# A change to a kernel

A Trainium2 kernel in raw Bass. Each change is traced through the code before it is run; then its result is given, and at the end why.

## The inputs

From the reference program:

~~~python
D_MODEL = 1024
BATCH = 1
SEQ = 1024
DEPTH = 1
MEM_LEN = 256
EXPAND = 2
D_MIX = EXPAND * D_MODEL
GLA_HEADS = 4
GLA_HEAD_K = 128
GLA_HEAD_V = 256
GLA_KEY_WIDTH = GLA_HEADS * GLA_HEAD_K
GLA_VAL_WIDTH = GLA_HEADS * GLA_HEAD_V
GLA_LOWRANK = 16
GLA_GATE_TAU = 16.0
HGRN_HEADS = 4
HGRN_HEAD_DIM = 128
HGRN_WIDTH = HGRN_HEADS * HGRN_HEAD_DIM
LB_FLOOR = 1e-30
XATTN_HEADS = 4
XATTN_HEAD_DIM = 128
XATTN_WIDTH = XATTN_HEADS * XATTN_HEAD_DIM
SPLIT_SIZES = (GLA_KEY_WIDTH, GLA_KEY_WIDTH, GLA_VAL_WIDTH, GLA_LOWRANK,
               HGRN_WIDTH, HGRN_WIDTH, HGRN_WIDTH,
               XATTN_WIDTH,
               D_MIX)
D_IN_PROJ = 6160
CHUNK = 16
NORM_EPS = 1e-6
PLE_DIM = 256
CHUNK_2 = 128
A_GROUPS = 8
A_GROUP_DIM = D_MODEL // A_GROUPS
A_WIDTH = A_GROUPS * A_GROUP_DIM
B_HEADS = 8
B_QK_DIM = 64
B_V_DIM = 2 * B_QK_DIM
B_QK_WIDTH = B_HEADS * 2 * B_QK_DIM
B_WIDTH = B_HEADS * B_V_DIM
Q_BLOCK = 128
ROPE_THETA = 10000.0
LN_EPS = 1e-5
RMS_EPS = 1e-5
def setup_inputs(seed=0):
    out = dict(first_inputs(seed))
    for name, value in second_inputs(seed + 1).items():
        if name != "x":
            out[name + "_2"] = value
    return out
def setup_inputs(seed=0):
    import zlib
    import numpy as np
    out = dict(_drawn_inputs(seed))
    spreads = {}
    factors = {'gla_b_gate': 3.449,
     'a_ln_g_2': 35.718,
     'a_ln_b_2': 64.0,
     'a_b_s_2': 8.0,
     'b_lam_q1_2': 3.693,
     'b_lam_k1_2': 8.0,
     'b_lam_q2_2': 64.0,
     'b_lam_k2_2': 64.0,
     'b_subln_g_2': 8.0}
    for name, (base, spread) in spreads.items():
        noise = np.random.default_rng([zlib.crc32(name.encode()), seed]).standard_normal(out[name].shape)
        drawn = base * np.exp(spread * noise) if base else spread * noise
        out[name] = __import__('jax').numpy.asarray(drawn.astype(out[name].dtype))
    for name, factor in factors.items():
        out[name] = (out[name] * factor).astype(out[name].dtype)
    return out
~~~

## The kernel

This version passes the check below. Parts that the changes do not touch are left out, as marked.

~~~python
from contextlib import ExitStack
import concourse.bass as bass
import concourse.mybir as mybir
import numpy as np
F32 = mybir.dt.float32
F32R = mybir.dt.float32r
I32 = mybir.dt.int32
ACT = mybir.ActivationFunctionType
ALU = mybir.AluOpType
AX = mybir.AxisListType
P = 128
TOK = 1024
D = 1024
KT = D // P
NT = TOK // P
HALF = 512
CB = 256
SLOTS = 4
MEM = 256
MT = MEM // P
# ... lines 21 to 24 left out
HEADS = 4
LEVELS = 7
CH = HALF // P
# ... lines 28 to 40 left out
Q1, K1, HQ, HF, XQ, GATE = 0, 512, 1024, 1536, 2048, 2560
# ... lines 42 to 45 left out
NORM, MEMN, GLAB, HLB, GLAN, HGN, XAN, SUBG, E1, E2, ROOT = 0, 8, 16, 20, 24, 26, 27, 28, 29, 30, 31
def build(nc, I, out):
    def dram(name, shape):
        return nc.dram_tensor(name, shape, F32, kind="Internal").ap()
    feat1 = dram("feat1", [ROWS1, TOK])
# ... lines 51 to 55 left out
    mixT = dram("mixT", [2 * D, TOK])
# ... lines 57 to 59 left out
    ybT = dram("ybT", [D, TOK])
    prodB = dram("prodB", [D, TOK])
    ctx = ExitStack()
    with ctx:
        def sb(name, shape, dt=F32, where=ctx):
            return where.enter_context(nc.sbuf_tensor(name, shape, dt))
        def sem(name):
            return ctx.enter_context(nc.semaphore(name))
        ident = sb("ident", [P, P])
        causal = sb("causal", [P, P])
        cols = sb("cols", [P, 32])
        lbc = sb("lbc", [P, 8, HEADS])
        lst = sb("lst", [P, NT, 16])
        small = sb("small", [P, 64])
        at_hi = sb("at_hi", [P, KT, TOK], F32R)
        at_lo = sb("at_lo", [P, KT, TOK], F32R)
# ... lines 76 to 80 left out
            x0 = sb("x0", [P, NT, D], F32, own)
# ... lines 82 to 95 left out
        with ExitStack() as own:
# ... lines 97 to 106 left out
            rkT = sb("rec_kT", [P, 2, P], F32, own)
# ... lines 108 to 123 stand in the diff
                fill = sb("fill", [P, 2, TOK], F32, part)
# ... lines 125 to 130 stand in the diff
                peg = sb("ple_gate", [P, 2, HALF], F32, part)
                mpb = sb("merge_b", [P, 2, HALF], F32, part)
# ... lines 133 to 167 left out
        ps_gemm = [bank(0)[:, 0, :], bank(1)[:, 0, :]]
        ps_a = bank(2, 2)
        ps_b = bank(4, 2)
        ps_6, ps_7 = bank(6)[:, 0, :], bank(7)[:, 0, :]
        ps_fill = [ps_a[:, 0, :], ps_a[:, 1, :], ps_b[:, 0, :], ps_b[:, 1, :]]
        credits = {}
        def credited(name, engine, credit):
            s = sem(name)
            credits.setdefault(engine, []).append((s, credit))
            return s
# ... lines 178 to 183 left out
        tile_done = credited("tile_done", "pe", 8)
        tile_out = credited("tile_out", "act", 2)
# ... lines 186 to 188 left out
        fill_tp = sem("fill_tp")
# ... lines 190 to 195 stand in the diff
            ins.then_inc(step, 1)
            dve.wait_ge(step, dve_steps[0])
        def phase_end(eng, n):
            eng.drain().then_inc(phase, 1)
            eng.wait_ge(phase, 5 * n)
        def root(pool, to, of, eps, sem_, between):
            shape = list(of.shape)
            pool.tensor_tensor(to, of, cols[:, eps:eps + 1].broadcast_to(shape), ALU.add).then_inc(sem_, 1)
            pool.wait_ge(sem_, between)
            pool.tensor_tensor(to, to, cols[:, ROOT:ROOT + 1].broadcast_to(shape), ALU.pow).then_inc(sem_, 1)
        class Segment:
            g, u = 0, 0
            def __init__(self, n, form, func, dest, at, scale=1.0):
                self.n, self.form, self.func, self.dest, self.at, self.scale = n, form, func, dest, at, scale
                self.place(Segment.g, Segment.u, 2, 0)
                Segment.g += n
                Segment.u += n if func is not None else 0
                self.u_end = Segment.u
            def place(self, g, u, stride, it0):
                self.first, self.stride = g, stride
                self.g0, self.u0, self.at0 = g - it0 * stride, u - it0 * stride, self.at - it0 * 2 * CB
        def alternate(segs, it0):
            g, u = segs[0].first, segs[0].u0
            for n, s in enumerate(segs):
                s.place(g + 2 * n, u + 2 * n, 2 * len(segs), it0)
            return segs
        Segment.g = Segment.u = 0
        gemm1 = [
# ... lines 224 to 226 left out
            Segment(2, "F", ACT.Copy, feat1, HQ),
            Segment(6, "T", ACT.Copy, tok1, 0),
# ... lines 229 to 235 stand in the diff
        ]
        def load_pair(sp, pair):
            for b in range(2):
                row = sp.snap(pair * (2 * P) + b * P)
                sp.wait_ge(w_split, pair * 2 + (b + 1))
                sp.dma_start(w_raw[:, b, :, :].rearrange("p k n -> p (k n)"),
                             I["weights"][bass.ds(row, P), :]).then_inc(w_loaded[b], 16)
        def gemm_sp(sp, segs):
            with sp.Fori(segs[0].first // 2 + 1, min((segs[-1].first + segs[-1].n) // 2 + 1, TOTAL_BLOCKS // 2)) as pair:
                load_pair(sp, pair)
# ... lines 246 to 249 left out
        def low_of(pool, segs):
            with pool.Fori(segs[0].first // 2 + 1, min((segs[-1].first + segs[-1].n) // 2 + 1, TOTAL_BLOCKS // 2)) as it:
                for b in range(2):
                    split_low(pool, it, b)
# ... lines 254 to 257 left out
        PARTS = 4
# ... lines 259 to 283 left out
        def gemm_pe(pe, segs):
            for s in segs:
                with pe.Fori(0, s.n // 2) as it:
                    for b in range(2):
                        for i in range(4):
                            for part in range(PARTS):
                                gemm_part(pe, s, it, b, i, part)
# ... lines 291 to 305 left out
        def gemm_act(act, segs):
            for s in segs:
                with act.Fori(0, s.n // 2) as it:
                    for b in range(2):
                        if s.func is not None:
                            for i in range(4):
                                evacuate(act, s, it, b, i)
                        if s is not gemm_last[-1]:
# ... lines 314 to 320 stand in the diff
                for n in range(self.cuts[slot], self.cuts[slot + 1]):
                    pair, b, i, part = n // (8 * PARTS), n // (4 * PARTS) % 2, n // PARTS % 4, n % PARTS
                    gemm_part(pe, self.segs[pair], it, b, i, part)
            def tiles(self, slot):
                return range(self.cuts[slot] // PARTS, self.cuts[slot + 1] // PARTS)
# ... lines 326 to 334 stand in the diff
                        split_low(pool, it * len(self.segs) + (self.segs[0].g0 // 2 + n // 8 + 1), n // 4 % 2)
# ... lines 336 to 341 stand in the diff
            Beside(2, 4, [Segment(4, "F", ACT.Copy, feat2, ZA), Segment(4, "T", ACT.Copy, tok2, PG)], SLOT_SHARES),
            Beside(4, 8, [Segment(8, "F", ACT.Copy, feat2, GA)], SLOT_SHARES),
        )
        gemm_b = [Segment(4, "F", ACT.Copy, prodB, 0)]
        beside_mixing = Beside(0, NT // 4, gemm_b, [1] * 4)
# ... lines 347 to 368 stand in the diff
            sem(n) for n in ("scaled", "mem_tp", "mem_ev", "mem_prod", "mem_out"))
        def p0_sp(sp):
            sp.dma_start(mem_in[:], I["mem"].rearrange("(t p) d -> p t d", p=P)).then_inc(mem_ld, 16)
            for to, of in ((ident, "ident"), (cols, "cols"), (causal, "causal")):
                sp.dma_start(to[:], I[of]).then_inc(consts_in, 16)
# ... lines 374 to 381 stand in the diff
                sp.wait_ge(mem_prod, 2 * n + 2)
                sp.dma_start(w_mem[:, n, :, :].rearrange("p k n -> p (k n)"),
                             I["w_mem"][(n + 2) * P:(n + 3) * P, :]).then_inc(memw_ld[n], 16)
# ... lines 385 to 387 left out
            sp.wait_ge(mem_st, 32)
# ... lines 389 to 395 stand in the diff
                                     scale=D ** -0.5, accum_out=small[:, t:t + 1]).then_inc(ss_done, 1)
            act.wait_ge(consts_in, 48)
            for k in range(KT):
                act.wait_ge(mem_tp, k + 1)
                nc.scalar.activation(mem_t[:, k, :], ps_fill[k % 4][:, 0:MEM], ACT.Copy,
                                     scale=cols[:, MEMN + k:MEMN + k + 1]).then_inc(mem_ev, 1)
            for n in range(2 * KT):
                act.wait_ge(fill_tp, n + 1)
                nc.scalar.activation(at_hi[:, n % KT, n // KT * HALF:(n // KT + 1) * HALF], ps_fill[n % 4], ACT.Copy,
                                     scale=cols[:, NORM + n % KT:NORM + n % KT + 1]).then_inc(fill_hi, 1)
# ... lines 406 to 631 left out
        r_on = credited("r_on", "act", 1)
# ... lines 633 to 638 stand in the diff
        gla = Mixer(2, 1.0 / TAU, feat1[Q1:, :], feat1[K1:, :], 0)
        hgrn = Mixer(1, 1.0, feat1[HQ - HEADS * P:, :], hgk, HEADS * P)
# ... lines 641 to 670 left out
        def p2_sp(sp):
            load_gates(sp, 0, 0)
            sp.dma_start(reset[:], I["reset"].partition_broadcast(P)).then_inc(r_const, 16)
            load_qk(sp, 0, gla, 0)
            load_gates(sp, 0, 1)
            sp.dma_start(lmask[:].rearrange("p l n -> p (l n)"), I["lmask"]).then_inc(r_const, 16)
# ... lines 677 to 680 left out
# ... lines 681 to 686 stand in the diff
                sp.wait_ge(r_Z, head * 8 + 4)
                sp.wait_ge(r_sc, head * 8 + 4)
# ... lines 689 to 694 stand in the diff
            load_gate(sp, head, mixer, 1)
            store_mixed(sp, head, mixer, 0)
            if after:
# ... lines 698 to 701 left out
                load_values(sp, head + 1, after, 1)
            sp.wait_ge(r_mx, head * 8 + (8 + 1))
# ... lines 704 to 709 stand in the diff
        def unit_tokens(u):
            return slice(u * UNIT, (u + 1) * UNIT)
# ... lines 712 to 776 left out
        def head_dve_rec(dve, head, mixer, after):
            w = mixer.nv * P
            for c in range(NT):
# ... lines 780 to 785 left out
                if c < NT - 1:
                    dve.wait_ge(r_kv, head * 7 + (c + 2))
                    dve.wait_ge(r_o, head * 8 + (c + 1 + 8))
                    if c == 0:
                        nc.vector.tensor_copy(rS[:, 0:w], ps_6[:, 0:w]).then_inc(r_S, 1)
                    else:
                        nc.vector.scalar_tensor_tensor(rS[:, 0:w], rS[:, 0:w], rdec[:, c:c + 1], ps_6[:, 0:w],
# ... lines 793 to 798 stand in the diff
# ... lines 799 to 803 left out
            nc.vector.tensor_reduce(rsc[:, c % 2, :], rM[:].rearrange("p l n -> p n l"), AX.X, ALU.add).then_inc(r_R, 1)
# ... lines 805 to 820 left out
        def head_act_rec(act, head, mixer, after):
            w = mixer.nv * P
            for c in range(NT):
# ... lines 824 to 830 left out
                nc.scalar.activation(rjunk[:, 0:w], ps_b[:, 1, 0:w], ACT.Square, scale=w ** -0.5,
                                     accum_out=small[:, c:c + 1]).then_inc(r_ss, 1)
                act.wait_ge(r_rs, head * 16 + (2 * c + 2))
# ... lines 834 to 839 stand in the diff
            nc.scalar.activation(rkT[:, c % 2, :], ps_b[:, 0, 0:P], ACT.Copy).then_inc(r_kTe, 1)
# ... lines 841 to 843 left out
        def head_pe_rec(pe, head, mixer, after):
            w = mixer.nv * P
            for c in range(NT):
                u, tok = c // 2, slice(c % 2 * P, (c % 2 + 1) * P)
# ... lines 848 to 872 left out
        def rec_products(pe, head, c):
            u, tok = c // 2, slice(c % 2 * P, (c % 2 + 1) * P)
# ... lines 875 to 881 left out
            nc.tensor.matmul(ps_a[:, 1, 3 * P:4 * P], rk[:, here], rq[:, here], start=True, stop=True).then_inc(r_sc, 1)
# ... lines 883 to 990 stand in the diff
                    sp.wait_ge(fill_lo, before + k - 1)
                sp.dma_start(fill[:, k % 2, :], src[k * P:(k + 1) * P, :]).then_inc(fill_in[k % 2], 16)
        def fill_high(act, loads):
            for k in range(KT):
                act.wait_ge(fill_in[k % 2], 16 * ((loads + k) // 2 + 1))
                nc.scalar.activation(at_hi[:, k, :], fill[:, k % 2, :], ACT.Copy).then_inc(fill_hi, 1)
        def fill_low(dve, before):
            for k in range(KT):
                dve.wait_ge(fill_hi, before + k + 1)
# ... lines 1000 to 1024 stand in the diff
                                     accum_out=small[:, t:t + 1]).then_inc(n_ss, 1)
            for n in range(2 * KT):
# ... lines 1027 to 1057 stand in the diff
        d_const, d_in, d_in_v = sem("d_const"), sem("d_in"), sem("d_in_v")
# ... lines 1059 to 1077 left out
        DSCALE = DK ** -0.5
# ... lines 1079 to 1114 left out
        def p8_pool(pool):
            pool.wait_ge(d_taba, 3)
            rope(pool, dk, dtk, d_rk, 0)
            for gemm in beside_attention:
                with pool.Fori(gemm.h0, min(gemm.h1, B_HEADS - 1)) as it:
                    head_pool(pool, gemm, it, False)
            head_pool(pool, gemm, B_HEADS - 1, True)
# ... lines 1122 to 1312 left out
        def p7_sp(sp):
            for to, of in ((sws[:].rearrange("p g n -> p (g n)"), I["ws"]), (swm[:], I["wmask"]),
                           (sbs[:].rearrange("p g n -> p (g n)"), I["bs"].partition_broadcast(P)),
# ... lines 1316 to 1322 stand in the diff
                    row = sp.snap(it * (4 * P) + j * P)
                    sp.wait_ge(s_p, n + 1)
                    sp.wait_ge(s_y, n + 1)
                    sp.dma_start(sv[:, j % 2, :], tok2[bass.ds(row, P), VA:VA + D]).then_inc(s_in_v[j % 2], 16)
                    for to, at in ((su, UA), (sz, ZA)):
                        sp.dma_start(to[:, j % 2], feat2[at:at + D, bass.ds(row, P)].rearrange("(g p) n -> p g n", p=P)
                                     ).then_inc(s_in_u[j % 2], 16)
# ... lines 1330 to 1336 stand in the diff
                    act.wait_ge(s_in_u[j % 2], it * 64 + 32 * (j // 2 + 1))
# ... lines 1338 to 1346 left out
        def p7_pool(pool):
            with pool.Fori(0, LOOP) as it:
                for j in range(4):
                    pool.wait_ge(s_st1, it * 16 + (4 * j + 2))
                    root(pool, small[:, 2:3], small[:, 1:2], E2, s_rs, it * 8 + (2 * j + 1))
                    beside_mixing.lows(pool, it, j)
# ... lines 1353 to 1386 left out
        def p7_pe(pe):
            pe.wait_ge(fill_lo, FILLED3 + KT)
            pe.wait_ge(s_ws, 1)
            with pe.Fori(0, LOOP) as it:
                for j in range(4):
                    beside_mixing.products(pe, it, j)
                    pe.wait_ge(s_vn, it * 8 + (2 * j + 1))
                    pe.wait_ge(s_y, it * 4 + (j + 2))
                    for g in range(8):
                        last = nc.tensor.matmul(ps_a[:, g // 4, (g % 4) * P:(g % 4 + 1) * P], sv[:, j % 2, g * P:(g + 1) * P],
                                                sws[:, g, :], start=True, stop=True)
                    last.then_inc(s_p, 1)
# ... lines 1399 to 1469 left out
        def p9_dve(dve):
            s = gemm_a[0]
            with dve.Fori(0, 2) as it:
                for n in range(8):
# ... lines 1474 to 1483 left out
                    dve.wait_ge(tile_out, it * 8 + (4 * s.g0 + n + 3))
                    nc.vector.tensor_tensor(to, a, b, ALU.add).then_inc(m_out, 1)
                    dve.wait_ge(m_sum, it * 16 + (2 * n + 2))
                    x = X[:, n, bass.ds(it * HALF, HALF)]
                    nc.vector.scalar_tensor_tensor(x, x, ALPHA, e, ALU.mult, ALU.add).then_inc(e_out, 1)
# ... lines 1489 to 1503 stand in the diff
                        for t in (2 * (n - 5), 2 * (n - 5) + 1):
# ... lines 1505 to 1535 left out
        def _(sp):
# ... lines 1537 to 1540 left out
            phase_end(sp, 2)
# ... lines 1542 to 1559 stand in the diff
            give_credits(pool, "pool")
# ... lines 1561 to 1563 left out
            phase_end(pool, 2)
# ... lines 1565 to 1582 stand in the diff
            give_credits(act, "act")
# ... lines 1584 to 1586 left out
            phase_end(act, 2)
# ... lines 1588 to 1602 stand in the diff
            give_credits(dve, "dve")
# ... lines 1604 to 1607 left out
# ... lines 1608 to 1621 stand in the diff
# ... lines 1622 to 1626 left out
# ... lines 1627 to 1641 stand in the diff
# ... lines 1642 to 1657 left out
    weights = np.concatenate([blocks(w) for w in (
        main[:, 2560:3072], main[:, 0:1024], main[:, 2048:2560],
        main[:, 1024:2048], main[:, 3072:],
        a["w_out"][0][:D], a["w_out"][0][D:],
        w2[:, 3072:7168],
        w2[:, 1024:1536], w2[:, 0:512], w2[:, 1536:2048], w2[:, 512:1024],
# ... lines 1664 to 1690 left out
    feed, I = {}, {}
# ... lines 1692 to 1694 left out
        I[name] = nc.dram_tensor(f"in_{name}", v.shape, mybir.dt.from_np(v.dtype), kind="ExternalInput").ap()
# ... lines 1696 to 1699 left out
~~~

## The check

Each version is built for the chip and then run in the instruction-level simulator with its race detector on. The run must end, and the outputs must be finite and agree with the reference within bounds. A version can fail by a data race, a semaphore race, a deadlock, NaN or inf, wrong values, a read of memory that it has not written, or a refusal by the build. The simulator fills memory that was never written with NaN and refuses most reads of bytes that still belong to an earlier tile. The race detector takes semaphore waits and drains, with what follows from them, as order. Queue order serves between TensorE's matmuls and transposes, except in the row-tile case below; on another engine it does not order a compute instruction's write after an earlier compute instruction's read, whatever the distance. It also counts as data races, when nothing orders them, two engines on one PSUM bank and 32-partition quadrant, reads included; two matmuls from different row tiles of one tiling mode into one bank and quadrant; and two Pool instructions in which different Q7 cores both read or both write the same 16 partitions, the cores being counted from each operand's start partition. A wait on an engine's compute instruction covers its earlier compute instructions. Most reads of SBUF or PSUM bytes last written under another tensor's name are refused, padding included.

## Change 1, to the kernel above

~~~diff
--- before.py
+++ after.py
@@ -108,16 +108,7 @@
             ron = sb("rec_on", [P, 2, 2 * P], F32, own)
             rjunk = sb("rec_junk", [P, 2 * P], F32, own)
             rmx = sb("rec_mx", [P, 2, HALF], F32, own)
-        with ExitStack() as own:
-            cmk = sb("ca_mk", [P, HEADS, MEM], F32, own)
-            cmv = sb("ca_mv", [P, MT, HEADS * P], F32, own)
-            cq = sb("ca_q", [P, TOK], F32, own)
-            cg = sb("ca_gate", [P, TOK], F32, own)
-            cp = sb("ca_p", [P, CH, MEM], F32, own)
-            cpT = sb("ca_pT", [P, CH, MT, P], F32, own)
-            con = sb("ca_on", [P, CH, P], F32, own)
-            cjunk = sb("ca_junk", [P, CH, P], F32, own)
-            cmx = sb("ca_mx", [P, TOK], F32, own)
+            rfill = sb("rec_fill", [P, TOK], F32, own)
         with ExitStack() as own:
             X = sb("X", [P, NT, D], F32, own)
             with ExitStack() as part:
@@ -125,6 +116,17 @@
                 bc = sb("bc", [P, 2, D], F32, part)
                 xj = sb("xj", [P, D], F32, part)
                 branch = sb("branch", [P, KT, TOK], F32, part)
+            with ExitStack() as part:
+                sb("place_of_fill3", [P, 2, TOK], F32, part)
+                cmk = sb("ca_mk", [P, HEADS, MEM], F32, part)
+                cmv = sb("ca_mv", [P, MT, HEADS * P], F32, part)
+                cq = sb("ca_q", [P, 2, TOK], F32, part)
+                cg = sb("ca_gate", [P, 2, TOK], F32, part)
+                cp = sb("ca_p", [P, CH, MEM], F32, part)
+                cpT = sb("ca_pT", [P, CH, MT, P], F32, part)
+                con = sb("ca_on", [P, CH, P], F32, part)
+                cjunk = sb("ca_junk", [P, CH, P], F32, part)
+                cmx = sb("ca_mx", [P, 2, TOK], F32, part)
             with ExitStack() as part:
                 pT = sb("pT", [P, 2, TOK], F32, part)
                 wple = sb("wple", [P, 2, HALF], F32, part)
@@ -190,6 +192,7 @@
         fill_hi = sem("fill_hi")
         fill_lo = sem("fill_lo")
         step = sem("step")
+        FILLED0, FILLED1, FILLED2, FILLED3 = 2 * KT, 3 * KT, 4 * KT, 6 * KT
         dve_steps = [0]
         def link(dve, ins):
             dve_steps[0] += 1
@@ -229,7 +232,7 @@
             Segment(2, "F", ACT.Copy, feat1, XQ),
             Segment(8, "F", ACT.Silu, feat1, GATE),
         ]
-        gemm_out = [[Segment(4, "T", None, None, 0)] for h in range(2)]
+        gemm_out = [[Segment(4, "T", None, None, 0)], [Segment(2, "T", None, None, c) for c in (0, 2 * CB)]]
         gemm2 = [
             Segment(12, "T", ACT.Copy, tok2, QH),
             Segment(4, "F", ACT.Silu, feat2, ZB),
@@ -314,7 +317,7 @@
                             split_high(act, s, it, b)
         class Beside:
             def __init__(self, h0, h1, segs, shares):
-                self.h0, self.h1, self.segs = h0, h1, alternate(segs, h0)
+                self.h0, self.h1, self.segs = h0, h1, alternate(segs, h0) if len(segs) > 1 or h0 else segs
                 self.parts = len(segs) * 8 * PARTS
                 self.cuts = [round(self.parts * sum(shares[:n]) / sum(shares)) for n in range(len(shares) + 1)]
             def products(self, pe, it, slot):
@@ -326,9 +329,13 @@
             def results(self, act, it, slot):
                 for n in self.tiles(slot):
                     s, b, i = self.segs[n // 8], n // 4 % 2, n % 4
-                    evacuate(act, s, it, b, i)
+                    if s.func is not None:
+                        evacuate(act, s, it, b, i)
                     if i == 3:
                         split_high(act, s, it, b)
+            def sums(self, dve, it, slot):
+                for n in self.tiles(slot):
+                    sum_tile(dve, self.segs[n // 8], it, n // 4 % 2, n % 4)
             def lows(self, pool, it, slot):
                 for n in self.tiles(slot):
                     if n % 4 == 3:
@@ -336,6 +343,7 @@
             def weights(self, sp, it):
                 for n in range(len(self.segs)):
                     load_pair(sp, it * len(self.segs) + (self.segs[0].g0 // 2 + n + 1))
+        beside_cross = Beside(0, HEADS // 2, gemm_out[0], [3, 2, 3] * 4)
         SLOT_SHARES = [6] + sum([[1.5 + 0.25 * qb, 1.5] for qb in range(NT)], []) + [3]
         beside_attention = (
             Beside(0, 2, [Segment(4, "T", ACT.Copy, tok2, VA), Segment(4, "F", ACT.Copy, feat2, UA)], SLOT_SHARES),
@@ -347,22 +355,23 @@
         gemm_a = [Segment(4, "F", None, None, 0)]
         gemm_last = [Segment(2, "T", None, None, c) for c in (0, 2 * CB)]
         assert Segment.g == TOTAL_BLOCKS
+        def sum_tile(dve, s, it, b, i):
+            dve.wait_ge(tile_done, it * 8 + (4 * (s.g0 + b) + i + 9))
+            x = X[:, 2 * i:2 * i + 2, bass.ds(it * (2 * CB) + (s.at0 + b * CB), CB)]
+            nc.vector.tensor_tensor(x, ps_gemm[i % 2].rearrange("p (t n) -> p t n", t=2), x, ALU.add).then_inc(tile_out, 1)
         def gemm_dve_add(dve, segs):
             for s in segs:
                 with dve.Fori(0, s.n // 2) as it:
                     for b in range(2):
                         for i in range(4):
-                            dve.wait_ge(tile_done, it * 8 + (4 * (s.g0 + b) + i + 9))
-                            x = X[:, 2 * i:2 * i + 2, bass.ds(it * (2 * CB) + (s.at0 + b * CB), CB)]
-                            nc.vector.tensor_tensor(x, ps_gemm[i % 2].rearrange("p (t n) -> p t n", t=2), x,
-                                                    ALU.add).then_inc(tile_out, 1)
+                            sum_tile(dve, s, it, b, i)
         def all_stored(eng, segs):
             for n in range(SLOTS):
                 eng.wait_ge(stored[n], 16 * (segs[-1].u_end + 1))
         def all_products(eng, segs):
             eng.wait_ge(tile_done, 4 * (segs[-1].first + segs[-1].n) + 8)
         consts_in, mem_ld, ss_done, rs_done = (sem(n) for n in ("consts_in", "mem_ld", "ss_done", "rs_done"))
-        x_ld = [sem(f"x_ld{t}") for t in range(NT)]
+        x_ld = [sem(f"x_ld{t}") for t in range(NT // 2)]
         memw_ld = [sem("memw_ld0"), sem("memw_ld1")]
         mem_st = sem("mem_st")
         scaled, mem_tp, mem_ev, mem_prod, mem_out = (
@@ -374,8 +383,9 @@
             for n in range(2):
                 sp.dma_start(w_mem[:, n, :, :].rearrange("p k n -> p (k n)"),
                              I["w_mem"][n * P:(n + 1) * P, :]).then_inc(memw_ld[n], 16)
-            for t in range(NT):
-                sp.dma_start(x0[:, t, :], I["x"][t * P:(t + 1) * P, :]).then_inc(x_ld[t], 16)
+            for t in range(0, NT, 2):
+                sp.dma_start(x0[:, t:t + 2, :], I["x"][t * P:(t + 2) * P, :].rearrange("(t p) d -> p t d", p=P)
+                             ).then_inc(x_ld[t // 2], 16)
             with sp.Fori(0, 1) as pair:
                 load_pair(sp, pair)
             for n in range(2):
@@ -389,7 +399,7 @@
         def p0_act(act):
             junk = stage[:].rearrange("p (a b) n -> p a (b n)", a=2)
             for t in range(MT + NT):
-                act.wait_ge(mem_ld if t < MT else x_ld[t - MT], 16)
+                act.wait_ge(mem_ld if t < MT else x_ld[(t - MT) // 2], 16)
                 if t >= 2:
                     act.wait_ge(ss_done, t - 1)
                 nc.scalar.activation(junk[:, t % 2], mem_in[:, t, :] if t < MT else x0[:, t - MT, :], ACT.Square,
@@ -633,6 +643,7 @@
         r_F = credited("r_F", "pe", 2)
         r_mx = credited("r_mx", "dve", 1)
         r_st = credited("r_st", "sp", 16)
+        r_fill = sem("r_fill")
         class Mixer:
             def __init__(self, nv, scale, q, k, at):
                 self.nv, self.scale, self.q, self.k, self.at = nv, scale, q, k, at
@@ -681,6 +692,8 @@
             every_head(sp, head_sp)
             sp.wait_ge(r_st, 16 * (2 * 2 * HEADS + 1))
         def head_sp(sp, head, mixer, after):
+            if mixer is hgrn:
+                fill_gla(sp, head, 0)
             if after:
                 sp.wait_ge(r_E, head * 16 + 8)
                 load_gates(sp, head + 1, 0)
@@ -689,6 +702,9 @@
                 load_qk(sp, head + 1, after, 0)
                 sp.wait_ge(r_E, head * 16 + 16)
                 load_gates(sp, head + 1, 1)
+            if mixer is hgrn:
+                fill_gla(sp, head, 1)
+            if after:
                 sp.wait_ge(r_o, head * 8 + (4 + 8))
                 load_values(sp, head + 1, after, 0)
             sp.wait_ge(r_mx, head * 8 + (4 + 1))
@@ -704,6 +720,25 @@
             if after:
                 load_gate(sp, head + 1, after, 0)
             store_mixed(sp, head, mixer, 1)
+        FILL_OF = FILLED0 - 2 * HEADS
+        def fill_part(eng, head, p):
+            k = 2 * head - 2 * HEADS + p if isinstance(head, int) else eng.snap(head * 2 - 2 * HEADS + p)
+            return bass.ds(k, 1)
+        def fill_gla(sp, head, p):
+            row = 2 * (head - HEADS) * P + p * P if isinstance(head, int) else sp.snap(head * (2 * P) - 2 * HEADS * P + p * P)
+            sp.wait_ge(r_st, 16 * (2 * HEADS + 1))
+            sp.wait_ge(fill_lo, head * 2 + (FILL_OF + p))
+            sp.dma_start(rfill[:], mixT[bass.ds(row, P), :]).then_inc(r_fill, 16)
+        def fill_gla_high(act, head, p):
+            act.wait_ge(r_fill, head * 32 + (16 * p + 16 - 32 * HEADS))
+            nc.scalar.activation(at_hi[:, fill_part(act, head, p), :].rearrange("p o n -> p (o n)"), rfill[:],
+                                 ACT.Copy).then_inc(fill_hi, 1)
+        def fill_gla_low(dve, head, p):
+            k = fill_part(dve, head, p)
+            dve.wait_ge(fill_hi, head * 2 + (FILL_OF + p + 1))
+            nc.vector.tensor_tensor(at_lo[:, k, :].rearrange("p o n -> p (o n)"), rfill[:],
+                                    at_hi[:, k, :].rearrange("p o n -> p (o n)").bitcast(F32),
+                                    ALU.subtract).then_inc(fill_lo, 1)
         def block_halves(ap, s):
             v = ap.rearrange("p (n a s) -> p n a s", a=2, s=s)
             return v[:, :, 0, :], v[:, :, 1, :]
@@ -793,6 +828,8 @@
                                                        ALU.mult, ALU.add).then_inc(r_S, 1)
                 if c:
                     gated(dve, head, mixer, c - 1)
+                if mixer is hgrn and c in (3, 7):
+                    fill_gla_low(dve, head, c // 4)
             gated(dve, head, mixer, NT - 1)
         def rec_scores(dve, head, c):
             dve.wait_ge(r_sc, head * 8 + (c + 1))
@@ -834,6 +871,8 @@
                 act.wait_ge(r_F, head * 8 + (c + 1))
                 nc.scalar.activation(ron[:, c % 2, 0:w], ps_b[:, 1, 0:w], ACT.Copy,
                                      scale=small[:, 8 + c:9 + c]).then_inc(r_on, 1)
+                if mixer is hgrn and c in (2, 6):
+                    fill_gla_high(act, head, c // 4)
         def rec_keys(act, head, c):
             act.wait_ge(r_kt, head * 7 + (c + 1))
             act.wait_ge(r_kv, head * 7 + (max(c - 1, 0) + 1))
@@ -883,108 +922,135 @@
             if c < NT - 1:
                 pe.wait_ge(r_kTe, head * 7 + (c + 1))
                 nc.tensor.transpose(ps_b[:, 0, 0:P], rZ[:, u, KS, tok], ident[:]).then_inc(r_kt, 1)
-        c_in, c_nm, c_r, c_t, c_te, c_o, c_ss, c_f, c_F = (
-            sem(n) for n in ("c_in", "c_nm", "c_r", "c_t", "c_te", "c_o", "c_ss", "c_f", "c_F"))
-        c_s, c_rs, c_mem = sem("c_s"), sem("c_rs"), sem("c_mem")
+        c_in, c_mem = [sem("c_in0"), sem("c_in1")], sem("c_mem")
+        c_nm, c_r, c_t, c_te, c_o, c_ss, c_f, c_F = (
+            sem(n) for n in ("c_nm", "c_r", "c_t", "c_te", "c_o", "c_ss", "c_f", "c_F"))
+        c_s, c_rs = sem("c_s"), sem("c_rs")
         c_e = credited("c_e", "act", 4)
         c_on = credited("c_on", "dve", 1)
-        c_mx = credited("c_mx", "dve", 1)
-        c_st = credited("c_st", "sp", 16)
+        c_mx = credited("c_mx", "dve", 4)
+        c_st = [credited(f"c_st{j}", "act", 16) for j in range(2)]
+        x_in, bc_in, x2_st = sem("x_in"), sem("bc_in"), sem("x2_st")
         C_AT = GATE + 3 * 512
         XSCALE = P ** -0.5
+        PAIRS = HEADS // 2
+        def halves():
+            return [(j, hf, 2 * j + hf) for j in range(2) for hf in range(2)]
         def p3_sp(sp):
             sp.dma_start(cmk[:].rearrange("p h m -> p (h m)"), mk_dram).then_inc(c_mem, 16)
             sp.dma_start(cmv[:].rearrange("p t n -> p (t n)"), mv_dram).then_inc(c_mem, 16)
-            with sp.Fori(0, HEADS) as it:
-                row = sp.snap(it * P)
-                sp.wait_ge(c_mx, it * 2 + 1)
-                sp.dma_start(cq[:], feat1[XQ:XQ + 512, :][bass.ds(row, P), :]).then_inc(c_in, 16)
-                sp.dma_start(cg[:], feat1[C_AT:C_AT + 512, :][bass.ds(row, P), :]).then_inc(c_in, 16)
-                sp.wait_ge(c_mx, it * 2 + 3)
-                sp.dma_start(mixT[3 * 512:4 * 512, :][bass.ds(row, P), :], cmx[:]).then_inc(c_st, 16)
-            sp.wait_ge(c_st, 16 * (HEADS + 1))
+            with sp.Fori(0, PAIRS) as it:
+                for j in range(2):
+                    row = sp.snap(it * (2 * P) + j * P)
+                    sp.wait_ge(c_mx, it * 4 + (2 * j + 2))
+                    sp.dma_start(cq[:, j, :], feat1[XQ:XQ + 512, :][bass.ds(row, P), :]).then_inc(c_in[j], 16)
+                    sp.dma_start(cg[:, j, :], feat1[C_AT:C_AT + 512, :][bass.ds(row, P), :]).then_inc(c_in[j], 16)
+                    if j == 0:
+                        t = slice(0, NT)
+                        sp.dma_start(X[:, :, bass.ds(sp.snap(it * HALF), HALF)],
+                                     I["x"].rearrange("(t p) d -> p t d", p=P)[:, :, bass.ds(sp.snap(it * HALF), HALF)]
+                                     ).then_inc(x_in, 16)
+                beside_cross.weights(sp, it)
         def p3_pe(pe):
             pe.wait_ge(c_mem, 32)
-            with pe.Fori(0, HEADS) as it:
-                pe.wait_ge(c_in, it * 32 + 32)
-                for hf in range(2):
-                    pe.wait_ge(c_e, it * 8 + (4 * hf + 4))
-                    for j in range(CH):
-                        t = CH * hf + j
-                        last = nc.tensor.matmul(ps_a[:, j // 2, (j % 2) * MEM:(j % 2 + 1) * MEM], cq[:, t * P:(t + 1) * P],
-                                                cmk[:, bass.ds(it, 1), :].rearrange("p o m -> p (o m)"),
+            pe.wait_ge(fill_lo, FILLED1)
+            with pe.Fori(0, PAIRS) as it:
+                for j, hf, n in halves():
+                    head = pe.snap(it * 2 + j)
+                    col = pe.snap(it * (2 * P) + j * P)
+                    if hf == 0:
+                        pe.wait_ge(c_in[j], it * 32 + 32)
+                    pe.wait_ge(c_e, it * 16 + (4 * n + 4))
+                    for b in range(CH):
+                        t = CH * hf + b
+                        last = nc.tensor.matmul(ps_a[:, b // 2, (b % 2) * MEM:(b % 2 + 1) * MEM], cq[:, j, t * P:(t + 1) * P],
+                                                cmk[:, bass.ds(head, 1), :].rearrange("p o m -> p (o m)"),
                                                 start=True, stop=True)
                     last.then_inc(c_s, 1)
-                    pe.wait_ge(c_e, it * 8 + (4 * hf + 8))
-                    if True:
-                        pe.wait_ge(c_on, it * 2 + (hf + 1))
-                    for j in range(CH):
+                    beside_cross.products(pe, it, 3 * n)
+                    pe.wait_ge(c_e, it * 16 + (4 * n + 8))
+                    pe.wait_ge(c_on, it * 4 + (n + 1))
+                    for b in range(CH):
                         for m in range(MT):
-                            n = MT * j + m
-                            last = nc.tensor.transpose(ps_b[:, n // 4, (n % 4) * P:(n % 4 + 1) * P],
-                                                       cp[:, j, m * P:(m + 1) * P], ident[:])
+                            i = MT * b + m
+                            last = nc.tensor.transpose(ps_b[:, i // 4, (i % 4) * P:(i % 4 + 1) * P],
+                                                       cp[:, b, m * P:(m + 1) * P], ident[:])
                     last.then_inc(c_t, 1)
-                    pe.wait_ge(c_te, it * 2 + (hf + 1))
-                    for j in range(CH):
+                    beside_cross.products(pe, it, 3 * n + 1)
+                    pe.wait_ge(c_te, it * 4 + (n + 1))
+                    for b in range(CH):
                         for m in range(MT):
-                            last = nc.tensor.matmul(ps_6[:, j * P:(j + 1) * P], cpT[:, j, m, :],
-                                                    cmv[:, m, bass.ds(it * P, P)], start=(m == 0), stop=(m == MT - 1))
+                            last = nc.tensor.matmul(ps_6[:, b * P:(b + 1) * P], cpT[:, b, m, :],
+                                                    cmv[:, m, bass.ds(col, P)], start=(m == 0), stop=(m == MT - 1))
                     last.then_inc(c_o, 1)
-                    pe.wait_ge(c_on, it * 2 + (hf + 2))
-                    pe.wait_ge(c_mx, it * 2 + (hf + 1))
-                    for j in range(CH):
-                        last = nc.tensor.transpose(ps_7[:, j * P:(j + 1) * P], con[:, j, :], ident[:])
+                    beside_cross.products(pe, it, 3 * n + 2)
+                    pe.wait_ge(c_on, it * 4 + (n + 2))
+                    pe.wait_ge(c_mx, it * 4 + (n + 4))
+                    for b in range(CH):
+                        last = nc.tensor.transpose(ps_7[:, b * P:(b + 1) * P], con[:, b, :], ident[:])
                     last.then_inc(c_F, 1)
         def p3_act(act):
-            with act.Fori(0, HEADS) as it:
-                for hf in range(2):
-                    act.wait_ge(c_nm, it * 2 + (hf + 1))
-                    for j in range(CH):
-                        nc.scalar.activation(cp[:, j, :], ps_a[:, j // 2, (j % 2) * MEM:(j % 2 + 1) * MEM], ACT.Exp,
-                                             bias=small[:, 4 + j:5 + j], scale=XSCALE,
-                                             accum_out=small[:, 8 + j:9 + j]).then_inc(c_e, 1)
-                    act.wait_ge(c_t, it * 2 + (hf + 1))
+            with act.Fori(0, PAIRS) as it:
+                for j, hf, n in halves():
+                    act.wait_ge(c_nm, it * 4 + (n + 1))
+                    for b in range(CH):
+                        nc.scalar.activation(cp[:, b, :], ps_a[:, b // 2, (b % 2) * MEM:(b % 2 + 1) * MEM], ACT.Exp,
+                                             bias=small[:, 4 + b:5 + b], scale=XSCALE,
+                                             accum_out=small[:, 8 + b:9 + b]).then_inc(c_e, 1)
+                    beside_cross.results(act, it, 3 * n)
+                    act.wait_ge(c_t, it * 4 + (n + 1))
                     nc.scalar.activation(cpT[:].rearrange("p j m n -> p (j m n)"), ps_b[:].rearrange("p a n -> p (a n)"),
                                          ACT.Copy).then_inc(c_te, 1)
-                    act.wait_ge(c_o, it * 2 + (hf + 1))
-                    act.wait_ge(c_r, it * 2 + (hf + 1))
-                    for j in range(CH):
-                        nc.scalar.activation(cjunk[:, j, :], ps_6[:, j * P:(j + 1) * P], ACT.Square,
-                                             scale=small[:, 16 + j:17 + j], accum_out=small[:, 20 + j:21 + j]).then_inc(c_ss, 1)
+                    beside_cross.results(act, it, 3 * n + 1)
+                    act.wait_ge(c_o, it * 4 + (n + 1))
+                    act.wait_ge(c_r, it * 4 + (n + 1))
+                    for b in range(CH):
+                        nc.scalar.activation(cjunk[:, b, :], ps_6[:, b * P:(b + 1) * P], ACT.Square,
+                                             scale=small[:, 16 + b:17 + b], accum_out=small[:, 20 + b:21 + b]).then_inc(c_ss, 1)
+                    beside_cross.results(act, it, 3 * n + 2)
+                    if hf == 1:
+                        act.wait_ge(c_mx, it * 4 + (n + 5))
+                        act.dma_start(mixT[3 * 512:4 * 512, :][bass.ds(it * (2 * P) + j * P, P), :], cmx[:, j, :]).then_inc(c_st[j], 16)
+            for j in range(2):
+                act.wait_ge(c_st[j], 16 * (PAIRS + 1))
         def p3_pool(pool):
-            with pool.Fori(0, HEADS) as it:
-                for hf in range(2):
-                    pool.wait_ge(c_ss, it * 8 + (4 * hf + 4))
-                    root(pool, small[:, 24:28], small[:, 20:24], E1, c_rs, it * 4 + (2 * hf + 1))
+            with pool.Fori(0, PAIRS) as it:
+                for j, hf, n in halves():
+                    for i in range(2):
+                        beside_cross.lows(pool, it, 3 * n + i)
+                    pool.wait_ge(c_ss, it * 16 + (4 * n + 4))
+                    root(pool, small[:, 24:28], small[:, 20:24], E1, c_rs, it * 8 + (2 * n + 1))
+                    beside_cross.lows(pool, it, 3 * n + 2)
         def p3_dve(dve):
-            with dve.Fori(0, HEADS) as it:
-                for hf in range(2):
-                    n = lambda per: it * (2 * per) + hf * per
-                    dve.wait_ge(c_s, it * 2 + (hf + 1))
+            with dve.Fori(0, PAIRS) as it:
+                for j, hf, n in halves():
+                    dve.wait_ge(c_s, it * 4 + (n + 1))
                     nc.vector.reduce_max(small[:, 0:4], ps_a[:].rearrange("p a (j m) -> p (a j) m", m=MEM),
                                          AX.X).then_inc(c_f, 1)
-                    dve.wait_ge(c_f, it * 6 + (3 * hf + 1))
+                    dve.wait_ge(c_f, it * 12 + (3 * n + 1))
                     nc.vector.tensor_scalar(small[:, 4:8], small[:, 0:4], -XSCALE, None, ALU.mult).then_inc(c_nm, 1)
-                    dve.wait_ge(c_e, it * 8 + (4 * hf + 8))
+                    if n == 0:
+                        dve.wait_ge(x_in, it * 16 + 16)
+                    beside_cross.sums(dve, it, 3 * n)
+                    dve.wait_ge(c_e, it * 16 + (4 * n + 8))
                     nc.vector.reciprocal(small[:, 12:16], small[:, 8:12]).then_inc(c_f, 1)
-                    dve.wait_ge(c_f, it * 6 + (3 * hf + 2))
+                    dve.wait_ge(c_f, it * 12 + (3 * n + 2))
                     nc.vector.tensor_scalar(small[:, 16:20], small[:, 12:16], P ** -0.5, None, ALU.mult).then_inc(c_r, 1)
-                    dve.wait_ge(c_rs, it * 4 + (2 * hf + 2))
+                    beside_cross.sums(dve, it, 3 * n + 1)
+                    dve.wait_ge(c_rs, it * 8 + (2 * n + 2))
                     nc.vector.tensor_tensor(small[:, 28:32], small[:, 24:28], small[:, 12:16], ALU.mult).then_inc(c_f, 1)
-                    dve.wait_ge(c_f, it * 6 + (3 * hf + 3))
+                    dve.wait_ge(c_f, it * 12 + (3 * n + 3))
                     nc.vector.tensor_tensor(con[:], ps_6.rearrange("p (j n) -> p j n", n=P),
                                             small[:, 28:32].rearrange("p (j o) -> p j o", o=1).broadcast_to([P, CH, P]),
                                             ALU.mult).then_inc(c_on, 1)
+                    beside_cross.sums(dve, it, 3 * n + 2)
                     if hf == 0:
-                        dve.wait_ge(c_st, it * 16 + 16)
-                    dve.wait_ge(c_F, it * 2 + (hf + 1))
+                        dve.wait_ge(c_st[j], it * 16 + 16)
+                    dve.wait_ge(c_F, it * 4 + (n + 1))
                     tok = slice(hf * HALF, (hf + 1) * HALF)
-                    nc.vector.scalar_tensor_tensor(cmx[:, tok], ps_7, cols[:, XAN:XAN + 1], cg[:, tok], ALU.mult,
+                    nc.vector.scalar_tensor_tensor(cmx[:, j, tok], ps_7, cols[:, XAN:XAN + 1], cg[:, j, tok], ALU.mult,
                                                    ALU.mult).then_inc(c_mx, 1)
-        x_in, bc_in, x2_st = sem("x_in"), sem("bc_in"), sem("x2_st")
         n_ss, n_rs, n_scaled = sem("n_ss"), sem("n_rs"), sem("n_scaled")
-        FILLED0, FILLED1, FILLED2 = 2 * KT, 3 * KT, 4 * KT
-        FILLED3 = 6 * KT
         def fill_load(sp, src, before, loads):
             for k in range(KT):
                 if k >= 2:
@@ -1000,25 +1066,21 @@
                 nc.vector.tensor_tensor(at_lo[:, k, :], fill[:, k % 2, :], at_hi[:, k, :].bitcast(F32),
                                         ALU.subtract).then_inc(fill_lo, 1)
         def p4_sp(sp):
-            sp.dma_start(X[:], I["x"].rearrange("(t p) d -> p t d", p=P)).then_inc(x_in, 16)
+            for j in range(2):
+                sp.wait_ge(c_st[j], 16 * (PAIRS + 1))
+            fill_load(sp, mixT[D:2 * D, :], FILLED1, 0)
             sp.dma_start(bc[:, 0, :], I["final_norm"].partition_broadcast(P)).then_inc(bc_in, 16)
-            fill_load(sp, mixT[0:D, :], FILLED0, 0)
-            gemm_sp(sp, gemm_out[0])
-            all_products(sp, gemm_out[0])
-            fill_load(sp, mixT[D:2 * D, :], FILLED1, KT)
             gemm_sp(sp, gemm_out[1])
             for t in range(NT):
                 sp.wait_ge(n_scaled, t + 1)
                 sp.dma_start(x2_dram[t * P:(t + 1) * P, :], X[:, t, :]).then_inc(x2_st, 16)
             sp.wait_ge(x2_st, 16 * NT)
         def p4_act(act):
+            all_products(act, gemm_out[0])
             fill_high(act, 0)
-            gemm_act(act, gemm_out[0])
-            all_products(act, gemm_out[0])
-            fill_high(act, KT)
             gemm_act(act, gemm_out[1])
-            act.wait_ge(tile_out, 4 * (gemm_out[1][0].first + 4) + 2)
             for t in range(NT):
+                act.wait_ge(tile_out, 4 * (gemm_out[1][1].first + 1) + t // 2 + 3)
                 if t:
                     act.wait_ge(n_ss, t)
                 nc.scalar.activation(xj[:], X[:, t, :], ACT.Square, scale=D ** -0.5,
@@ -1027,31 +1089,41 @@
                 act.wait_ge(fill_tp, 2 * KT + n + 1)
                 nc.scalar.activation(at_hi[:, n % KT, n // KT * HALF:(n // KT + 1) * HALF], ps_fill[n % 4],
                                      ACT.Copy).then_inc(fill_hi, 1)
+        def last_sum(dve, s, n):
+            dve.wait_ge(tile_done, 4 * s.first + n + 9)
+            c = slice(s.at + n // 4 * CB, s.at + (n // 4 + 1) * CB)
+            x = X[:, 2 * (n % 4):2 * (n % 4) + 2, c]
+            nc.vector.tensor_tensor(x, ps_gemm[n % 2].rearrange("p (t n) -> p t n", t=2), x, ALU.add).then_inc(tile_out, 1)
         def p4_dve(dve):
-            fill_low(dve, FILLED0)
-            dve.wait_ge(x_in, 16)
-            gemm_dve_add(dve, gemm_out[0])
             all_products(dve, gemm_out[0])
             fill_low(dve, FILLED1)
-            gemm_dve_add(dve, gemm_out[1])
+            gemm_dve_add(dve, gemm_out[1][:1])
             dve.wait_ge(bc_in, 16)
-            for t in range(NT):
-                dve.wait_ge(n_rs, 2 * t + 2)
-                rs = small[:, 16 + t:17 + t]
-                nc.vector.scalar_tensor_tensor(X[:, t, :], X[:, t, :], rs, bc[:, 0, :], ALU.mult,
-                                               ALU.mult).then_inc(n_scaled, 1)
+            for n in range(8):
+                last_sum(dve, gemm_out[1][1], n)
+                if n > 4:
+                    residual_norm(dve, 2 * (n - 5))
+            residual_norm(dve, NT - 2)
             for n in range(2 * KT):
                 k, h = n % KT, n // KT
                 dve.wait_ge(fill_hi, FILLED2 + n + 1)
                 part = slice(h * HALF, (h + 1) * HALF)
                 nc.vector.tensor_tensor(at_lo[:, k, part], ps_fill[n % 4], at_hi[:, k, part].bitcast(F32),
                                         ALU.subtract).then_inc(fill_lo, 1)
+        def residual_norm(dve, t0):
+            for t in (t0, t0 + 1):
+                dve.wait_ge(n_rs, 2 * t + 2)
+                nc.vector.scalar_tensor_tensor(X[:, t, :], X[:, t, :], small[:, 16 + t:17 + t], bc[:, 0, :], ALU.mult,
+                                               ALU.mult).then_inc(n_scaled, 1)
         def p4_pe(pe):
-            pe.wait_ge(fill_lo, FILLED1)
-            gemm_pe(pe, gemm_out[0])
             pe.wait_ge(fill_lo, FILLED2)
             gemm_pe(pe, gemm_out[1])
             fill_transposes(pe, X, FILLED2, n_scaled, 0)
+        def p4_pool(pool):
+            low_of(pool, gemm_out[1])
+            for t in range(NT):
+                pool.wait_ge(n_ss, t + 1)
+                root(pool, small[:, 16 + t:17 + t], small[:, t:t + 1], E1, n_rs, 2 * t + 1)
         def p5_pe(pe):
             pe.wait_ge(fill_lo, FILLED3)
             gemm_pe(pe, gemm2)
@@ -1316,7 +1388,7 @@
                            (sgb[:, 0, :], I["a_ln_g"].partition_broadcast(P)),
                            (sgb[:, 1, :], I["a_ln_b"].partition_broadcast(P))):
                 sp.dma_start(to, of).then_inc(s_const, 16)
-            fill_load(sp, ybT, FILLED3, 2 * KT)
+            fill_load(sp, ybT, FILLED3, KT)
             with sp.Fori(0, LOOP) as it:
                 for j in range(4):
                     n = it * 4 + j
@@ -1330,7 +1402,7 @@
                     if j == 1:
                         beside_mixing.weights(sp, it)
         def p7_act(act):
-            fill_high(act, 2 * KT)
+            fill_high(act, KT)
             with act.Fori(0, LOOP) as it:
                 for j in range(4):
                     v, u, z = sv[:, j % 2, :], su[:, j % 2], sz[:, j % 2]
@@ -1489,15 +1561,10 @@
             branch_low(dve, FILLED3 + 2 * KT)
             dve.wait_ge(e_out, 2 * NT + 2)
             gemm_dve_add(dve, gemm_last[:1])
-            s = gemm_last[1]
             for n in range(8):
-                t0 = 4 * s.first + n
-                dve.wait_ge(tile_done, t0 + 9)
-                c = slice(s.at + n // 4 * CB, s.at + (n // 4 + 1) * CB)
-                x = X[:, 2 * (n % 4):2 * (n % 4) + 2, c]
-                nc.vector.tensor_tensor(x, ps_gemm[n % 2].rearrange("p (t n) -> p t n", t=2), x, ALU.add).then_inc(tile_out, 1)
+                last_sum(dve, gemm_last[1], n)
                 if n >= 4:
-                    dve.wait_ge(tile_out, t0 + 3)
+                    dve.wait_ge(tile_out, 4 * gemm_last[1].first + n + 3)
                     for t in (2 * (n - 4), 2 * (n - 4) + 1):
                         last_norm(dve, t)
                     if n >= 5:
@@ -1542,18 +1609,17 @@
             p2_sp(sp)
             phase_end(sp, 3)
             p3_sp(sp)
+            p4_sp(sp)
             phase_end(sp, 4)
-            p4_sp(sp)
-            phase_end(sp, 5)
             gemm_sp(sp, gemm2)
             all_stored(sp, gemm2)
-            phase_end(sp, 6)
+            phase_end(sp, 5)
             p8_sp(sp)
             all_stored(sp, beside_attention[-1].segs)
-            phase_end(sp, 7)
+            phase_end(sp, 6)
             p7_sp(sp)
             all_stored(sp, gemm_b)
-            phase_end(sp, 8)
+            phase_end(sp, 7)
             p9_sp(sp)
         @block.gpsimd
         def _(pool):
@@ -1565,18 +1631,14 @@
             p2_pool(pool)
             phase_end(pool, 3)
             p3_pool(pool)
+            p4_pool(pool)
             phase_end(pool, 4)
-            low_of(pool, gemm_out[0] + gemm_out[1])
-            for t in range(NT):
-                pool.wait_ge(n_ss, t + 1)
-                root(pool, small[:, 16 + t:17 + t], small[:, t:t + 1], E1, n_rs, 2 * t + 1)
+            low_of(pool, gemm2)
             phase_end(pool, 5)
-            low_of(pool, gemm2)
+            p8_pool(pool)
             phase_end(pool, 6)
-            p8_pool(pool)
+            p7_pool(pool)
             phase_end(pool, 7)
-            p7_pool(pool)
-            phase_end(pool, 8)
             p9_pool(pool)
         @block.scalar
         def _(act):
@@ -1588,15 +1650,14 @@
             p2_act(act)
             phase_end(act, 3)
             p3_act(act)
+            p4_act(act)
             phase_end(act, 4)
-            p4_act(act)
+            gemm_act(act, gemm2)
             phase_end(act, 5)
-            gemm_act(act, gemm2)
+            p8_act(act)
             phase_end(act, 6)
-            p8_act(act)
+            p7_act(act)
             phase_end(act, 7)
-            p7_act(act)
-            phase_end(act, 8)
             p9_act(act)
         @block.vector
         def _(dve):
@@ -1608,14 +1669,13 @@
             p2_dve(dve)
             phase_end(dve, 3)
             p3_dve(dve)
+            p4_dve(dve)
             phase_end(dve, 4)
-            p4_dve(dve)
             phase_end(dve, 5)
+            p8_dve(dve)
             phase_end(dve, 6)
-            p8_dve(dve)
+            p7_dve(dve)
             phase_end(dve, 7)
-            p7_dve(dve)
-            phase_end(dve, 8)
             p9_dve(dve)
         @block.tensor
         def _(pe):
@@ -1627,15 +1687,14 @@
             p2_pe(pe)
             phase_end(pe, 3)
             p3_pe(pe)
+            p4_pe(pe)
             phase_end(pe, 4)
-            p4_pe(pe)
+            p5_pe(pe)
             phase_end(pe, 5)
-            p5_pe(pe)
+            p8_pe(pe)
             phase_end(pe, 6)
-            p8_pe(pe)
+            p7_pe(pe)
             phase_end(pe, 7)
-            p7_pe(pe)
-            phase_end(pe, 8)
             p9_pe(pe)
 def blocks(w, width=CB):
     k, n = w.shape
~~~

### Trace

1. The hunks in order.
- The cross-attention scope goes. `rfill` (4 KiB) joins the recurrence scope. The cross buffers move behind `X` and `place_of_fill3`, and `cq`, `cg`, `cmx` are doubled.
- The FILLED constants move up.
- `gemm_out[1]` becomes two Segments of 2.
- `Beside` skips `alternate` for one segment at h0=0, and gains `sums`. `beside_cross` and `sum_tile` are new.
- `x_ld` is halved.
- `r_fill` and the `fill_gla*` helpers run inside HGRN heads.
- p3 is rewritten for PAIRS=2, with gemm_out[0] beside it and X loaded in halves.
- p4 loses the first fill and gemm, and its norm is pipelined with `last_sum`.
- p7's load count becomes KT. p9 uses `last_sum`.
- The phase between p3 and p4 goes.

2. Space. The cross part holds 8+4+4+8+8+4+4+2+2+8 = 52 KiB behind X. The first part holds fill 8, bc 8, xj 4, branch 32 = 52 KiB. The peak behind X is unchanged. The recurrence scope grows 4 KiB; its total cannot be formed from the printed lines.

3. Overlays, now that no barrier parts p3 and p4. `fill` sits on `place_of_fill3`, which nothing uses. `bc` covers `cmk` and `cmv`; `xj` covers `cq[:,0]`. Could bc land while PE still reads cmk? That needs both of act's stores of each half, the last one behind `c_mx`, behind `c_F`, behind PE's last score and value products. The bc write is ordered. xj is written by act after its own wait on c_st, so cq's reads are finished too.

4. GLA fill counts. FILL_OF = 16-8 = 8. Head 4, p=0: row 0, `fill_lo` >= 16, `r_fill` >= 16, `fill_hi` >= 17. Head 4, p=1: row 128, fill_lo >= 17, r_fill >= 32. Head 7, p=1: row 896, k=7, fill_lo >= 23, r_fill >= 128. Eight rows blocks are covered. rfill is single, but each load waits for the previous low, which itself followed the high. `r_st` >= 144 is the credit 16 plus all eight GLA stores; no HGRN store has been issued before head 4's waits, so no other increment can stand in.

5. Does that fill close a cycle? At head 4 act's c=2 needs the p=0 load, which sp issues first, needing only head 3's stores. DVE's low at c=3 needs act's c=2. sp's p=1 load needs that low, then act's c=6 and DVE's c=7 follow. The half-1 gate load and half-0 store come after p=1 on sp, but the low at c=3 follows `gated(2)`, which uses the gate half loaded already. At head 5 sp waits for fill_lo 18, given at head 4's c=7. No cycle in the printed lines. at_hi and at_lo had their last readers in gemm1, behind phase ends.

6. Slots of beside_cross. Shares sum to 32, parts are 32, so cuts are 0,3,5,8,11,13,16,19,21,24,27,29,32. Tiles finish in slots 1,2,4,5,7,8,10,11. PE starts tile 1 at part 4 (slot 1), tile 2 at slot 3, tile 3 at part 12 (slot 4), tile 4 at slot 6. Tile 3 needs tile 1's sum, which DVE does in slot 2, before its `c_F` wait of n=0. Tile 2 needs tile 0's sum from slot 1. Each bank is free in time.

7. Does DVE's sum block something PE needs? Slot 1's sum follows `c_r`; PE reaches slot 1 after `c_t` with no need of it. Slot 2's sum follows `c_on`, which is what PE waits for next. Act's slot 5 split needs tile 3, which PE makes after c_o; act has already issued `c_ss`. Pool does slot 5's low after root, so root is not held back. These queues advance.

8. Weight loads. At it=0 sp loads pair first/2+1, at it=1 first/2+2. At it=1 sp waits for c_mx 6, then 8 (credit 4 plus all four of it 0), before the weights that act needs in slot 5 of it 1. Act does not need them earlier. `alternate` on one segment at h0=0 gives stride 2 and the same bases as the constructor, so the exclusion changes nothing.

9. cross counts. PE for n: c_e 4n+4 frees ps_a; c_on n+1 frees ps_b and ps_6; c_mx n+4 frees ps_7. At n=0 all are met by credits 4, 1, 4. At it=1,n=3: c_e 32 for scores and 36 for transposes, c_mx 11 means seven results. Final c_e is 4+32 = 36. DVE c_f runs 3 per n, 24 in all. `con` is rewritten only after the prior c_F. cmx half j waits c_st[j] at 16 then 32, so its prior store is done. Act's store at n=1 waits 6, at n=3 waits 8: exactly the halves written.

10. X. The half for it=1 is loaded after c_mx 6, after DVE has passed x_in 16; only one load is outstanding. It writes columns 512 to 1023 while sums run in 0 to 511, disjoint bytes. DVE waits x_in before any sum of the half.

11. Refill in p4. Act and DVE both call `all_products(gemm_out[0])` before writing at_hi and at_lo. Counts: 24 becomes 32 = FILLED2, transposes bring 48 = FILLED3. p7's load count KT matches eight earlier loads of fill.

12. Norm pipeline. The last segment starts at f; sum n raises tile_out to 4f+n+3. Act for t waits 4f+4+t//2+3, which is sum 4+t//2, the last columns of that token pair. But act must first leave gemm_act, whose last split depends on tile 7. Tile 7 needs sum 5. DVE executes `last_sum(5)` before `residual_norm(0)` because of `n > 4`, so PE can finish; pool's lows finish and its roots follow. Norms cover 0,2,4 in the loop and 6 after. X's in-place write follows act's read through n_rs.

13. `small` reuse: p4's accumulations in columns 0 to 7 follow DVE's sums, hence its p3 reads; pool's columns 16 to 23 follow n_ss, after act's p3 reads. p9 keeps its numeric waits. Phase numbers are 4 to 7 on all five engines.

14. `x_ld`: act's index (t-MT)//2 gives 0 to 3, each one 16-count DMA of two token tiles. Other p0 uses are left out. Operands are legal: Pool touches no PSUM, and the store from the Activation queue is a plain HWDGE DMA.

15. Weighing: nothing found fails. The riskiest access is bc's load over cmk without a barrier, closed by `sp.wait_ge(c_st[j], 16 * (PAIRS + 1))`. Residual doubt lies in the recurrence scope's unseen space and in hidden waits of gemm_part and the splits. The forecast is a pass.

Verdict before the run: it passes the check (chance of passing: 82 in 100).

### Result

The version passed the check.

## Why change 1 passed

A near version failed with a semaphore race:

~~~text
SemaphoreRace: DVE (I-7031) waits for semaphore $190 c_st >= 48, which can be met by Activation (I-3964) (incremented it to 48) and also by Activation (I-4011) (incremented it to 64): on hardware the wait may pass after either.
~~~

From that version to this one:

~~~diff
--- before.py
+++ after.py
@@ -930,5 +930,5 @@
         c_on = credited("c_on", "dve", 1)
         c_mx = credited("c_mx", "dve", 4)
-        c_st = credited("c_st", "act", 32)
+        c_st = [credited(f"c_st{j}", "act", 16) for j in range(2)]
         x_in, bc_in, x2_st = sem("x_in"), sem("bc_in"), sem("x2_st")
         C_AT = GATE + 3 * 512
@@ -1011,6 +1011,7 @@
                     if hf == 1:
                         act.wait_ge(c_mx, it * 4 + (n + 5))
-                        act.dma_start(mixT[3 * 512:4 * 512, :][bass.ds(it * (2 * P) + j * P, P), :], cmx[:, j, :]).then_inc(c_st, 16)
-            act.wait_ge(c_st, 16 * (HEADS + 2))
+                        act.dma_start(mixT[3 * 512:4 * 512, :][bass.ds(it * (2 * P) + j * P, P), :], cmx[:, j, :]).then_inc(c_st[j], 16)
+            for j in range(2):
+                act.wait_ge(c_st[j], 16 * (PAIRS + 1))
         def p3_pool(pool):
             with pool.Fori(0, PAIRS) as it:
@@ -1045,5 +1046,5 @@
                     beside_cross.sums(dve, it, 3 * n + 2)
                     if hf == 0:
-                        dve.wait_ge(c_st, it * 32 + (16 * j + 16))
+                        dve.wait_ge(c_st[j], it * 16 + 16)
                     dve.wait_ge(c_F, it * 4 + (n + 1))
                     tok = slice(hf * HALF, (hf + 1) * HALF)
@@ -1066,5 +1067,6 @@
                                         ALU.subtract).then_inc(fill_lo, 1)
         def p4_sp(sp):
-            sp.wait_ge(c_st, 16 * (HEADS + 2))
+            for j in range(2):
+                sp.wait_ge(c_st[j], 16 * (PAIRS + 1))
             fill_load(sp, mixT[D:2 * D, :], FILLED1, 0)
             sp.dma_start(bc[:, 0, :], I["final_norm"].partition_broadcast(P)).then_inc(bc_in, 16)
~~~

The easiest place to break is the reuse of `cmx`. The Activation queue issues its store for j=0 and then for j=1 without waiting for the first to land, and DVE rewrites `cmx[:, 0]` at it=1. `dve.wait_ge(c_st[j], it * 16 + 16)` keeps it right. With a credit of 16 it asks for 16, then 32, and only the it=0 store of that same half can give 32. The it=1 store of half j waits for `c_mx`, which DVE raises only after that wait, so each semaphore has one store in flight.

The near version had one `c_st` with credit 32 and the target `it * 32 + (16 * j + 16)`. At it=1, j=0 this is 48. The message says that I-3964 raises it to 48 and I-4011 to 64, and that the wait may pass after either; these are likely the it=0 stores of j=0 and j=1. If the second lands first, 48 is met while the first may still read `cmx[:, 0]`.

The message gives the verdict. The rule behind it is on the DMA page of the Trainium skill: completion is not FIFO per issuing engine, and two DMAs in flight on one semaphore can fill each other's count.

On a chip. No chip run of this version is shown, and a pass in the simulator leaves that open.

The trace in hindsight. The forecast was right. Step 9 decided it: "cmx half j waits c_st[j] at 16 then 32, so its prior store is done". The counts hold, but the step does not say what the separate semaphores are for. Step 3 uses the final value correctly: 16 * (PAIRS + 1) is 48 for each half. Step 2 left the recurrence scope's total open, and step 15 left the hidden waits of `gemm_part` and the splits open; the pass settles the fit and, for the checker, those waits. Steps 5, 12 and 14 also rested partly on left-out lines.

To carry over. When a double-buffered store is moved so that two DMAs can be in flight, check that each buffer's reuse waits on a semaphore that no store outside the count can raise, unless its increment is ordered after the wait or after the increments that the wait counts. While both stores are in flight, a partial count shared by both buffers does not tell which store has landed.
